# A change to a kernel

A Trainium2 kernel in raw Bass. Each change is traced through the code before it is run; then its result is given, and at the end why.

## The inputs

From the reference program:

~~~python
D_MODEL = 1024
BATCH = 1
SEQ = 512
DEPTH = 1
N_META = 16
ATT_HEADS = 4
ATT_HEAD_DIM = 64
ATT_V_DIM = 2 * ATT_HEAD_DIM
REC_HEADS = 4
REC_DK = 128
REC_DV = 128
ATT_WIDTH = ATT_HEADS * ATT_V_DIM
REC_WIDTH = REC_HEADS * REC_DV
MIX_WIDTH = ATT_WIDTH + REC_WIDTH
COL_SIZES = (
    ATT_HEADS * 2 * ATT_HEAD_DIM,
    ATT_HEADS * 2 * ATT_HEAD_DIM,
    ATT_WIDTH,
    REC_HEADS * REC_DK,
    REC_HEADS * REC_DK,
    REC_WIDTH,
    REC_WIDTH,
)
IN_COLS = sum(COL_SIZES)
SPLIT_POINTS = tuple(int(v) for v in np.cumsum(COL_SIZES)[:-1])
Q_BLOCK = 128
REC_CHUNK = 64
ROPE_THETA = 10000.0
PEER_HEADS = 8
PEER_QUERY_DIM = 256
N_KEYS = 128
N_EXPERTS = N_KEYS * N_KEYS
PEER_TOPK = 16
PEER_BLOCK = 128
EPS = 1e-6
EXPAND = 2
D_MIX = EXPAND * D_MODEL
D_SSD = D_MIX // 2
D_MLA = D_MIX - D_SSD
SSD_HEAD_DIM = 64
SSD_HEADS = D_SSD // SSD_HEAD_DIM
SSD_GROUPS = 2
SSD_HPG = SSD_HEADS // SSD_GROUPS
SSD_STATE = 128
CONV_WIDTH = 4
CHUNK = 128
MLA_HEADS = 8
D_FF = 2816
def setup_inputs(seed=0):
    out = dict(first_inputs(seed))
    for name, value in second_inputs(seed + 1).items():
        if name != "x":
            out[name + "_2"] = value
    return out
def setup_inputs(seed=0):
    import zlib
    import numpy as np
    out = dict(_drawn_inputs(seed))
    spreads = {}
    factors = {'rec_norm_w': 3.631,
     'diff_lambda_k2': 6.195,
     'diff_subln_w': 2.832,
     'final_norm_w': 2.75,
     'norm_ffn1_2': 2.745,
     'conv_b_2': 7.426,
     'd_skip_2': 28.158,
     'ssd_norm_w_2': 9.423,
     'q_norm_w_2': 8.0,
     'kv_norm_w_2': 3.312,
     'mla_norm_w_2': 9.015,
     'norm_ffn2_2': 3.38}
    for name, (base, spread) in spreads.items():
        noise = np.random.default_rng([zlib.crc32(name.encode()), seed]).standard_normal(out[name].shape)
        drawn = base * np.exp(spread * noise) if base else spread * noise
        out[name] = __import__('jax').numpy.asarray(drawn.astype(out[name].dtype))
    for name, factor in factors.items():
        out[name] = (out[name] * factor).astype(out[name].dtype)
    return out
~~~

## The kernel

This version passes the check below. Parts that the changes do not touch are left out, as marked.

~~~python
import math
from contextlib import ExitStack
import concourse.bass as bass
import numpy as np
from concourse import mybir
F32 = mybir.dt.float32
F32R = mybir.dt.float32r
U32 = mybir.dt.uint32
I32 = mybir.dt.int32
ALU = mybir.AluOpType
ACT = mybir.ActivationFunctionType
AX = mybir.AxisListType
P = 128
D = 1024
KC = D // P
T = 512
# ... lines 17 to 20 left out
BANK = 512
# ... lines 22 to 24 left out
AH, AHD, AV = 4, 64, 128
RH, RK = 4, 128
SUB = 16
LAM0 = 0.2
PH, TOPK, NK = 8, 16, 128
# ... lines 30 to 32 left out
SH, SHD, SG, SN = 16, 64, 2, 128
HPG = SH // SG
MH, NOPE, ROPE, MV = 8, 64, 32, 128
QKD = NOPE + ROPE
QL, KVL = 384, 256
class Chain:
    def __init__(self, engine, semaphore, start):
        self.engine, self.semaphore, self.count, self.base = engine, semaphore, start, 0
# ... lines 41 to 62 left out
        self.core, self.name, self.handle = core, name, core.sem(name)
        self.base = core.sems[name][1]
    def at(self, n):
        return self.base + n
    def used(self, n):
        self.core.sems[self.name][1] = self.base + n
NAMES = {}
LIMIT = 229344
# ... lines 71 to 73 left out
def sbuf(nc, ctx, name, shape, dtype=F32):
    return ctx.enter_context(nc.sbuf_tensor(numbered(name), shape, dtype))
class Scratch:
    def __init__(self, nc, offset, end=None):
        self.nc, self.offset, self.end = nc, offset, end
    def sbuf(self, name, shape, dtype=F32):
        made = self.nc.alloc_sbuf_tensor_at(numbered(name), shape, dtype, offset=self.offset)
        self.offset += math.prod(shape[1:]) * 4 + 31 & ~31
        assert self.end is None or self.offset <= self.end, (name, self.offset, self.end)
        return made
# ... lines 84 to 86 left out
    def __init__(self, core, ctx, name, shape, scratch=None):
        def own(part):
            return sbuf(core.nc, ctx, part, shape, F32R) if scratch is None else scratch.sbuf(part, shape, F32R)
        self.high = own(f"{name}_high")
        self.low = own(f"{name}_low")
# ... lines 92 to 95 left out
def norm_to_features(core, x, ident, feat, scale, bias=None, meta=None, rstd_out=None, scratch=None, ahead=None):
# ... lines 97 to 99 left out
    with ExitStack() as ctx:
        def own(name, shape):
            return sbuf(nc, ctx, name, shape) if scratch is None else scratch.sbuf(name, shape)
        sq = own("norm_sq", [P, 2, D])
# ... lines 104 to 106 left out
        full = own("norm_full", [P, 4, T])
        banks = [psum(nc, ctx, f"norm_bank{i}", [P, BANK]) for i in range(7)]
        mbank = psum(nc, ctx, "norm_meta", [P, KC * NM])
        ss_clear, sq_done, sq_dve, ms_ready, rstd_ready, diag_ready, turned, whole, high, low = [
# ... lines 111 to 143 left out
        def _(dve):
# ... lines 145 to 154 left out
            dve.wait_ge(sq_dve.handle, sq_dve.at(n_tiles - SUMS_ACT))
            chain.link(dve.tensor_scalar(rstd[:, 0:n_tiles], ss[:, 0:n_tiles], 1.0 / D, EPS, ALU.mult, ALU.add))
            dve.reciprocal(rstd[:, 0:n_tiles], rstd[:, 0:n_tiles]).then_inc(ms_ready.handle, 1)
            dve.wait_ge(rstd_ready.handle, rstd_ready.at(1))
            for t in range(n_tiles):
                last = dve.tensor_scalar(diag[:, t, :], ident[:, :], rstd[:, t:t + 1], None, ALU.mult)
            last.then_inc(diag_ready.handle, 1)
# ... lines 162 to 168 left out
            for f in range(0 if bias is None else KC + 1):
                if f < KC:
# ... lines 171 to 173 left out
                    dve.tensor_scalar(full[:, f % 4, :], banks[f % 7][:, :], scale[:, f:f + 1], bias[:, f:f + 1],
                                      ALU.mult, ALU.add).then_inc(whole.handle, 1)
# ... lines 176 to 191 left out
        def _(pe):
            pe.wait_ge(diag_ready.handle, diag_ready.at(1))
# ... lines 194 to 209 left out
def load_first(core, t, dram):
    nc = core.nc
    with ExitStack() as ctx:
# ... lines 213 to 218 left out
        dots, exps = core.sem("small_dots"), core.sem("small_exps")
# ... lines 220 to 224 left out
        def _(sp):
# ... lines 226 to 230 left out
            sp.dma_start(t.ffn_norm[:, :], dram["ffn_norm_cols"]).then_inc(loaded, 16)
# ... lines 232 to 242 left out
        def _(dve):
            chain = core.chain(dve, "dve_step")
            dve.wait_ge(loaded, 16 * n_loads)
            for n in range(2):
                last = dve.tensor_tensor_reduce(out=lam_junk[:, n, :], in0=lam_in[:, 2 * n, :], in1=lam_in[:, 2 * n + 1, :],
                                                scale=1.0, scalar=0.0, op0=ALU.mult, op1=ALU.add,
# ... lines 249 to 251 left out
            dve.tensor_tensor(lb_in[:, :, :], lb_in[:, :, :], lb_top[:, :].unsqueeze(1).broadcast_to([P, 2, RH]),
                              ALU.subtract).then_inc(dots, 1)
# ... lines 254 to 262 left out
        def _(act):
            act.wait_ge(c_in, 16)
            act.activation(t.c_col[:, :], t.c_col[:, :], ACT.Silu)
            act.wait_ge(dots, 1)
# ... lines 267 to 277 left out
class Weights:
    RAW = 3
    def __init__(self, core, ctx, name, slabs, rooms=None, ring=2):
# ... lines 281 to 288 left out
        self.high, self.low, self.used = [Signal(core, f"{name}_{n}") for n in ("high", "low", "used")]
# ... lines 290 to 308 left out
    def split_low(self, dve, n):
        size = self.taken(self.slabs[n])
        dve.wait_ge(self.high.handle, self.high.at(n + 1))
        dve.tensor_tensor(self.w.low[:, n % self.RING, 0:size], self.raw[:, n % self.RAW, 0:size],
                          self.w.high[:, n % self.RING, 0:size].bitcast(F32), ALU.subtract).then_inc(self.low.handle, 1)
# ... lines 314 to 317 left out
    def high_first(self, act):
        for n in range(self.RING):
            self.split_high(act, n)
    def low_first(self, dve):
        for n in range(self.RING):
            self.split_low(dve, n)
        self.split = self.RING
# ... lines 325 to 334 left out
def project(core, feat, weights, moves, beside=None, beside_dve=None, before_moves=None, beside_act=None, beside_pe=None,
            banks_used=8):
    nc = core.nc
    BANKS = banks_used
    slabs = weights.slabs
    N = len(slabs)
    with ExitStack() as ctx:
        banks = [psum(nc, ctx, f"proj_bank{i}", [P, BANK]) for i in range(BANKS)]
        out_done, moved = [Signal(core, f"proj_{n}") for n in ("out_done", "moved")]
        low, used, taken = weights.low, weights.used, weights.taken
# ... lines 345 to 432 left out
        turned, swung_done = core.sem("rope_turned"), core.sem("rope_swung")
# ... lines 434 to 480 left out
        project(core, feat, weights, moves, beside, beside_dve, beside_pe=beside_pe, banks_used=6)
def first_attention(core, t, dram):
    nc = core.nc
    scale = AHD ** -0.5
# ... lines 485 to 487 left out
    with ExitStack() as ctx:
# ... lines 489 to 498 left out
        scored, max_ready, exp_done, weighed, turned, turned_moved, summed, out_moved = [
            core.sem(f"att_{n}") for n in ("scored", "max", "exp", "weighed", "turned", "turned_moved", "summed", "out_moved")]
# ... lines 501 to 558 left out
        def move_turned(act, u):
# ... lines 560 to 563 left out
            act.activation(w_meta[:, u % 2, :], meta_turned(u), ACT.Copy).then_inc(turned_moved, 1)
            act.activation(w_turned[:, u % 2, 0:i + 1, :], turn_bank[:, 0:i + 1, :], ACT.Copy).then_inc(turned_moved, 1)
        @block.scalar
        def _(act):
            for u in range(N):
                for half in range(2):
                    act.wait_ge(max_ready, 2 * u + (2 if long(u) else half + 1))
                    if u >= 2:
                        act.wait_ge(weighed, u - 1)
                    for c, (src, at, n) in enumerate(pieces(u, half)):
                        last = act.activation(prob[:, u % 2, half, at:at + n], src, ACT.Exp, bias=stat[:, u % 2, half, 1:2],
                                              scale=scale, accum_out=stat[:, u % 2, half, 2 + c:3 + c])
# ... lines 576 to 580 left out
        def _(dve):
            chain = core.chain(dve, "dve_step")
            dve.wait_ge(mask_in, 16)
            def maxima(u):
                for half in range(2):
                    own = stat[:, u % 2, half, :]
                    dve.wait_ge(scored, 2 * u + (2 if long(u) else half + 1))
# ... lines 588 to 595 left out
                    dve.tensor_scalar(own[:, 1:2], own[:, 0:1], -scale, None, ALU.mult).then_inc(max_ready, 1)
# ... lines 597 to 622 left out
def gated_scan(core, t, dram):
    nc = core.nc
    PARTS = ((0, 1), (3, 4), (6, 7))
    GATES = ((2, 0.5), (5, 1.0), (8, 0.5))
# ... lines 627 to 630 left out
    W = RH * RK
    with ExitStack() as ctx:
# ... lines 633 to 644 left out
        keys = sbuf(nc, ctx, "keys_t", [P, 2, W])
# ... lines 646 to 685 left out
        def _(act):
# ... lines 687 to 698 left out
            def move_gate(u):
                act.wait_ge(gates_done, u + 1)
                act.activation(t.gate[:, u // 2, (u % 2) * BANK:(u % 2 + 1) * BANK], gate_bank[u % 2][:, :], ACT.Copy,
                               scale=GATES[u // 2][1]).then_inc(gates_moved, 1)
            def move_keys(m):
# ... lines 704 to 706 left out
                act.activation(keys[0:size(m), m % 2, :], k_bank[0:size(m), :], ACT.Copy).then_inc(k_moved, 1)
# ... lines 708 to 717 left out
            for n in range(TT):
                act.wait_ge(o_summed, n + 1)
                act.activation(t.rec[:, n, :], gate_bank[n % 2][:, :], ACT.Copy).then_inc(o_moved, 1)
        @block.vector
        def _(dve):
# ... lines 723 to 746 left out
            dve.tensor_tensor(real(kd).rearrange("p h (n s) -> p h n s", s=P),
                              tiles[:, :, :, P - 1:P].broadcast_to([P, RH, TT, P]), tiles, ALU.subtract).then_inc(decays, 1)
            def differences(lv):
# ... lines 750 to 754 left out
                dve.tensor_tensor(side(dst, b, True), side(real(cum), b, True), origin, ALU.subtract).then_inc(diffs, 1)
# ... lines 756 to 878 left out
def first_merge(core, t, dram, w_out, half, room, sq, beside):
    nc = core.nc
    W = 2 * P
    END = 54
    with ExitStack() as ctx:
        feat = room.sbuf("mixed_t", [P, KC, W])
        ss = room.sbuf("head_ss", [P, 2, KC])
        banks = [psum(nc, ctx, f"merge_bank{i}", [P, BANK]) for i in range(4)]
        w_loaded, squared, sums, ms_ready, rstd_ready, gates, scaled, turned, moved, out_done = [
# ... lines 888 to 901 left out
        def _(act):
            for i in range(2):
                if i:
                    act.wait_ge(sums.handle, sums.at(1))
                for part in range(2):
                    act.activation(sq[:, part * BANK:(part + 1) * BANK], part_of(i, part), ACT.Square)\
                       .then_inc(squared.handle, 1)
                beside.weights(act, 2 * i + 2)
            act.activation(t.rg[:, 2 * half:2 * half + 2, :], t.rg[:, 2 * half:2 * half + 2, :], ACT.Silu)\
               .then_inc(gates.handle, 1)
            beside.weights(act, 6)
            act.wait_ge(ms_ready.handle, ms_ready.at(1))
            act.activation(ss[:, :, :], ss[:, :, :], ACT.Sqrt).then_inc(rstd_ready.handle, 1)
            beside.weights(act, 14)
            for g in range(4):
                act.wait_ge(turned.handle, turned.at(g + 1))
                for f in (2 * g, 2 * g + 1):
                    act.activation(feat[:, f, :], banks[g][:, (f % 2) * W:(f % 2 + 1) * W], ACT.Copy,
                                   scale=t.mixed_scale[:, f:f + 1]).then_inc(moved.handle, 1)
# ... lines 921 to 923 left out
        def _(dve):
            chain = core.chain(dve, "dve_step")
            for i in range(2):
                dve.wait_ge(squared.handle, squared.at(2 * i + 2))
                dve.tensor_reduce(ss[:, i, :], sq[:, :].rearrange("p (h v) -> p h v", v=P), AX.X, ALU.add)\
                   .then_inc(sums.handle, 1)
                beside.dots(dve, 2 * i + 3)
            dve.wait_ge(sums.handle, sums.at(2))
            chain.link(dve.tensor_scalar(ss[:, :, :], ss[:, :, :], 1.0 / P, EPS, ALU.mult, ALU.add))
            dve.reciprocal(ss[:, :, :], ss[:, :, :]).then_inc(ms_ready.handle, 1)
            beside.dots(dve, 9)
            dve.wait_ge(rstd_ready.handle, rstd_ready.at(1))
            dve.wait_ge(gates.handle, gates.at(1))
            for i in range(2):
                for part in range(2):
# ... lines 939 to 943 left out
                    else:
                        chain.link(last)
                        dve.tensor_tensor(part_of(i, 1), part_of(i, 1), t.rg[:, 2 * half + i, :], ALU.mult)\
                           .then_inc(scaled.handle, 1)
                beside.dots(dve, 10 + i)
            for u in range(4):
                beside.dots(dve, 18 + 8 * (u + 1) + 1)
                tile, c = 2 * half + u // 2, u % 2
                dve.wait_ge(out_done.handle, out_done.at(u + 1))
                x = t.x[:, tile, c * BANK:(c + 1) * BANK]
                dve.tensor_tensor(x, x, banks[u][:, :], ALU.add)
            beside.dots(dve, END)
        @block.tensor
        def _(pe):
            beside.sums(pe, 12)
            pe.wait_ge(scaled.handle, scaled.at(4))
            for g in range(4):
                for f in (2 * g, 2 * g + 1):
                    for i in range(2):
                        src = part_of(i, f // 4)[:, (f % 4) * P:(f % 4 + 1) * P]
                        at = (f % 2) * W + i * P
                        last = pe.transpose(banks[g][:, at:at + P], src, t.ident[:, :])
                last.then_inc(turned.handle, 1)
                beside.sums(pe, 13 + g)
            beside.sums(pe, 18)
            pe.wait_ge(moved.handle, moved.at(KC))
            if half == 0:
                pe.wait_ge(w_loaded.handle, w_loaded.at(32))
            for u in range(4):
                i, c = u // 2, u % 2
                for k in range(KC):
                    last = pe.matmul(banks[u][:, :], feat[:, k, i * P:(i + 1) * P], w_out[:, c, k, :],
                                     start=(k == 0), stop=(k == KC - 1))
                    if k == KC - 1:
                        last.then_inc(out_done.handle, 1)
                    beside.sums(pe, 18 + 8 * u + k + 1)
            beside.sums(pe, END)
        for s, n in ((w_loaded, 32 * (half == 0)), (squared, 4), (sums, 2), (ms_ready, 1), (rstd_ready, 1), (gates, 1),
# ... lines 982 to 1001 stand in the diff
            sp.dma_start(row_w[:, :], dram["ffn_norm_w"].broadcast_to([P, D])).then_inc(row_in.handle, 16)
            weights.load_first(sp)
            sp.dma_start(keys[:, :, :], dram["peer_subkeys"]).then_inc(keys_in.handle, 16)
        @block.gpsimd
        def _(pool):
            beside.gathers(pool, END)
        @block.scalar
        def _(act):
            act.activation(sq[:, 0, :], t.x[:, first, :], ACT.Square, accum_out=ss[:, 0:1]).then_inc(sq_act.handle, 1)
# ... lines 1011 to 1020 stand in the diff
        def _(dve):
            chain = core.chain(dve, "dve_step")
            dve.tensor_tensor_reduce(out=sq[:, 1, :], in0=t.x[:, first + 1, :], in1=t.x[:, first + 1, :], scale=1.0,
                                     scalar=0.0, op0=ALU.mult, op1=ALU.add, accum_out=ss[:, 1:2]).then_inc(sq_dve.handle, 1)
            beside.dots(dve, 2)
            dve.wait_ge(sq_act.handle, sq_act.at(1))
            dve.wait_ge(sq_dve.handle, sq_dve.at(1))
            chain.link(dve.tensor_scalar(ss[:, :], ss[:, :], 1.0 / D, EPS, ALU.mult, ALU.add))
            dve.reciprocal(ss[:, :], ss[:, :]).then_inc(ms_ready.handle, 1)
            beside.dots(dve, 5)
            dve.wait_ge(rstd_ready.handle, rstd_ready.at(1))
# ... lines 1032 to 1057 stand in the diff
            beside.sums(pe, 6)
            pe.wait_ge(diag_ready.handle, diag_ready.at(1))
            for g in range(4):
                for f in (2 * g, 2 * g + 1):
                    for i in range(2):
                        last = pe.matmul(banks[g][:, f % 2, i * P:(i + 1) * P], t.x[:, first + i, f * P:(f + 1) * P],
                                         diag[:, i, :], start=True, stop=True)
                last.then_inc(turned.handle, 1)
# ... lines 1066 to 1072 stand in the diff
    nc = core.nc
    W = 2 * P
    QB, RING, PACE = 2 * PH, weights.RING, 7
    END = PACE * QB + 8
    with ExitStack() as ctx:
        q_bank = [psum(nc, ctx, f"query_bank{i}", [P, BANK]) for i in range(2)]
        s_bank = [psum(nc, ctx, f"score_bank{i}", [P, TT, NK]) for i in range(2)]
        q_moved, s_done, s_moved = [Signal(core, f"query_{n}") for n in ("moved", "scored", "scores_moved")]
        low, q_done = weights.low, weights.used
        block = ctx.enter_context(nc.Block(no_gpsimd_drain=True))
        @block.sync
        def _(sp):
            if half == 0:
                experts.load(sp, dram)
            for b in range(weights.loaded, QB):
                weights.load(sp, b)
        @block.gpsimd
        def _(pool):
# ... lines 1091 to 1097 stand in the diff
                if b >= 3:
                    act.wait_ge(s_done.handle, s_done.at(b - 2))
                act.activation(query[:, b % 3, :], q_bank[b % 2][:, 0:W], ACT.Copy).then_inc(q_moved.handle, 1)
                if b + RING < QB:
                    weights.split_high(act, b + RING)
                if half == 0 and b == 9:
                    experts.exponentials(act, 0)
# ... lines 1105 to 1111 stand in the diff
                    weights.split_low(dve, b + RING)
                if half == 0 and b >= 5:
                    experts.route(dve, 2)
                beside.dots(dve, PACE * b + 13)
                dve.wait_ge(s_done.handle, s_done.at(b + 1))
                at = 4 * half * PH + b
                dve.tensor_copy(scores[:, at:at + 2 * PH + 1:2 * PH, :], s_bank[b % 2][:, 0:2, :]).then_inc(s_moved.handle, 1)
            beside.dots(dve, END)
        @block.tensor
        def _(pe):
            def score(b):
                pe.wait_ge(q_moved.handle, q_moved.at(b + 1))
                if b >= 2:
                    pe.wait_ge(s_moved.handle, s_moved.at(b - 1))
                for i in range(2):
                    last = pe.matmul(s_bank[b % 2][:, i, :], query[:, b % 3, i * P:(i + 1) * P], keys[:, b, :], start=True,
                                     stop=True)
                last.then_inc(s_done.handle, 1)
            for b in range(QB):
# ... lines 1131 to 1133 left out
                for k in range(KC):
                    chunk = slice(k * P, (k + 1) * P)
                    last = product(pe, q_bank[b % 2][:, 0:W], weights.columns(b, chunk),
# ... lines 1137 to 1140 left out
                    if b and k == 4:
                        if b == 1:
                            pe.wait_ge(keys_in.handle, keys_in.at(16))
# ... lines 1144 to 1148 left out
        for s, n in ((keys_in, 16), (q_moved, QB), (s_done, QB), (s_moved, QB)):
            s.used(n)
        beside.advance(END)
class Alone:
    def gathers(self, pool, k):
        pass
    def dots(self, dve, k):
        pass
# ... lines 1157 to 1162 left out
class Experts:
    RING, UNITS, AHEAD = 6, TT * PH, 2
    SETS = AHEAD + 1
# ... lines 1166 to 1168 left out
    def __init__(self, core, ctx, t, hidden, scores, room):
        self.core, self.t, self.hidden, self.scores = core, t, hidden, scores
# ... lines 1171 to 1173 left out
        self.rows_end = room.offset
# ... lines 1175 to 1178 left out
        self.top = room.sbuf("top", [P, 2, TOPK])
# ... lines 1180 to 1197 left out
        self.dotted, self.diag_ready, self.slot_free, self.added = [
            core.sem(f"slot_{n}") for n in ("dotted", "diag_ready", "free", "added")]
# ... lines 1200 to 1220 left out
    def dots(self, dve, k):
        while self.n_dve < self.upto(k, self.LEAD_DVE):
            n = self.n_dve
            b, tile = n % self.RING, n // SLOTS
            if n == 0:
                self.route(dve, self.AHEAD * TOPK - self.steps_done)
            dve.wait_ge(self.got[b], 16 * (n // self.RING + 1))
            dve.tensor_tensor_reduce(out=self.rows[:, b, 0:D], in0=self.rows[:, b, 0:D], in1=self.hidden[:, tile, :],
                                     scale=1.0, scalar=0.0, op0=ALU.mult, op1=ALU.add,
                                     accum_out=self.hid[:, 0, b:b + 1]).then_inc(self.dotted, 1)
            self.route(dve, 1)
            if tile >= 1 and n % SLOTS == (1 if tile == TT - 1 else 5):
                self.add(dve, tile - 1)
            self.n_dve += 1
# ... lines 1235 to 1238 left out
    def weights(self, act, k):
        chain = self.core.chain(act, "act_step")
        while self.n_act < self.upto(k, self.LEAD_ACT):
# ... lines 1242 to 1249 left out
            chain.link(act.activation(self.hid[:, 2, b:b + 1], self.hid[:, 1, b:b + 1], ACT.Copy,
                                      scale=self.gates[:, unit % self.SETS, n % TOPK:n % TOPK + 1]))
            act.activation(self.diag[:, b, :], self.t.ident[:, :], ACT.Copy, scale=self.hid[:, 2, b:b + 1])\
               .then_inc(self.diag_ready, 1)
# ... lines 1254 to 1261 left out
    def sums(self, pe, k):
        while self.n_pe < self.upto(k, 0):
            n = self.n_pe
            b, tile = n % self.RING, n // SLOTS
            pe.wait_ge(self.diag_ready, n + 1)
# ... lines 1267 to 1284 left out
    def route_unit(self, unit):
        top, top_i, top_f, best, best_i, soft = self.top, self.top_i, self.top_f, self.best, self.best_i, self.soft
        part_i, part_f, hit, key, cand = self.part_i, self.part_f, self.hit, self.key, self.cand
        SETS, AHEAD = self.SETS, self.AHEAD
# ... lines 1289 to 1326 left out
        self.dve.tensor_scalar(soft[:, 0, :], best[:, :], best[:, 0:1], None, ALU.subtract).then_inc(self.logits, 1)
# ... lines 1328 to 1353 left out
        if unit >= SETS:
            self.dve.wait_ge(self.diag_ready, (unit - SETS + 1) * TOPK)
# ... lines 1356 to 1358 left out
def experts_and_feed_forward(core, t, dram, e, feat, rooms, scale_gate, w_gate, w_up, w_down, next_pieces):
    nc = core.nc
    W = 2 * P
# ... lines 1362 to 1378 left out
    full = rooms[0].sbuf("tile_full", [P, 2, 4, P])
# ... lines 1380 to 1385 left out
    with ExitStack() as ctx:
        down = [psum(nc, ctx, f"early_down{u}", [P, BANK]) for u in range(4)]
        g_bank, u_bank = e.y[1][:, 0:BANK], e.y[1][:, BANK:D]
        last_in, sums, means, roots, normed, turn_ready, turned, whole, high, featured = [
            core.sem(f"tile_{n}") for n in ("last_in", "sums", "means", "roots", "normed", "turn_ready", "turned", "whole",
                                            "high", "featured")]
        w_in = [core.sem(f"early_in{i}") for i in range(RAW)]
        w_high, w_low, used, silu_done, act_full, act_high, act_done, summed, scaled, added = [
            core.sem(f"early_{n}") for n in ("high", "low", "used", "silu", "full", "act_high", "act_done", "summed", "scaled",
# ... lines 1395 to 1419 left out
        def _(dve):
            chain = core.chain(dve, "dve_step")
            at = [begin]
            def finish(tile, part):
# ... lines 1424 to 1436 left out
                elif part in (5, 6):
# ... lines 1438 to 1442 left out
                    last.then_inc(whole, 1)
# ... lines 1444 to 1455 left out
            def piece_low(p):
                dve.wait_ge(w_high, p + 1)
                dve.tensor_tensor(w.low[:, p % RING, :], raw[:, p % RAW, :], w.high[:, p % RING, :].bitcast(F32),
                                  ALU.subtract).then_inc(w_low, 1)
# ... lines 1460 to 1462 left out
            for p, (kind, f) in enumerate(order):
                slots_to(FIRST + PACE * (p + 1) + 1)
                if kind == "up":
                    dve.wait_ge(silu_done, f + 1)
                    dve.wait_ge(used, p + 1)
                    dve.tensor_tensor(silu[:, f % 2, :], silu[:, f % 2, :], u_bank[:, 0:W], ALU.mult).then_inc(act_full, 1)
                if p + RING < N:
                    piece_low(p + RING)
                if kind == "up":
                    slots_to(FIRST + PACE * (p + 1) + 2)
                    dve.wait_ge(act_high, f + 1)
                    dve.tensor_tensor(act_t.low[:, f % 2, :], silu[:, f % 2, :], act_t.high[:, f % 2, :].bitcast(F32),
                                      ALU.subtract).then_inc(act_done, 1)
# ... lines 1476 to 1490 left out
        def _(act):
            at = [begin]
            def finish(tile, part):
# ... lines 1494 to 1506 left out
                else:
                    g = part - 4
                    act.wait_ge(whole, 2 * tile + g + 1)
# ... lines 1510 to 1517 left out
            def piece_high(p):
# ... lines 1519 to 1521 left out
                act.activation(w.high[:, p % RING, :], raw[:, p % RAW, :], ACT.Copy).then_inc(w_high, 1)
# ... lines 1523 to 1525 left out
            for p, (kind, f) in enumerate(order):
                slots_to(FIRST + PACE * (p + 1))
                if kind == "gate":
# ... lines 1529 to 1531 left out
                    act.activation(silu[:, f % 2, :], g_bank[:, 0:W], ACT.Silu).then_inc(silu_done, 1)
                if p + RING < N:
                    piece_high(p + RING)
                if kind == "up":
# ... lines 1536 to 1539 left out
                    act.activation(act_t.high[:, f % 2, :], silu[:, f % 2, :], ACT.Copy).then_inc(act_high, 1)
# ... lines 1541 to 1544 left out
        def _(pe):
            at = [begin]
            def finish(tile):
                pe.wait_ge(turn_ready, tile + 1)
                if tile:
                    pe.wait_ge(whole, 2 * tile)
# ... lines 1551 to 1596 left out
        self.block, self.banks, self.feat, self.pieces, self.ready, self.turn = block, banks, feat, pieces, ready, turn
def mixer_out(core, t, ctx, dram, m, a, act_t, weights, gate, scale, shift, feat, pieces, gap, room, head_room):
    nc = core.nc
    n_blocks, low, used = weights.n, weights.low, weights.used
# ... lines 1601 to 1603 left out
    sq = room.sbuf("out_sq", [P, 2, BANK])
# ... lines 1605 to 1607 left out
    full = room.sbuf("out_full", [P, 4, T])
    banks = [psum(nc, ctx, f"out_bank{u}", [P, BANK]) for u in range(2 * TT)]
    summed, scaled, added, squared, means, roots, diags, turned, whole, high, low_done = [
# ... lines 1611 to 1682 left out
    def turn(pe, f):
        pe.wait_ge(whole.handle, whole.at(f - 3))
# ... lines 1685 to 1689 left out
    def _(act):
        act.wait_ge(norm_in, 16)
        for f in range(MF):
            act.wait_ge(mix_turned, f + 1)
            act.activation(act_t.high[:, f, :], banks[6 + f % 2][:, :], ACT.Copy, scale=norm[:, f:f + 1]).then_inc(mix_high, 1)
# ... lines 1695 to 1708 left out
        for n, (first, end) in enumerate(groups):
# ... lines 1710 to 1716 left out
            act.activation(rstd[:, first:end], rstd[:, first:end], ACT.Sqrt).then_inc(roots.handle, 1)
        for f in range(KC):
            act.wait_ge(whole.handle, whole.at(f + 1))
            act.activation(feat.high[:, f, :], full[:, f % 4, :], ACT.Copy).then_inc(high.handle, 1)
    @block.vector
    def _(dve):
# ... lines 1723 to 1725 left out
        for f in range(MF):
            dve.wait_ge(mix_high, f + 1)
            dve.scalar_tensor_tensor(act_t.low[:, f, :], banks[6 + f % 2][:, :], norm[:, f:f + 1],
                                     act_t.high[:, f, :].bitcast(F32), ALU.mult, ALU.subtract).then_inc(mix_low, 1)
# ... lines 1730 to 1744 left out
        for n, (first, end) in enumerate(groups):
            for u in range(2 * first, 2 * end):
# ... lines 1747 to 1750 left out
                dve.tensor_tensor(gated[:, u % 2, :], banks[u][:, :], gate[:, cols], ALU.mult).then_inc(scaled.handle, 1)
# ... lines 1752 to 1754 left out
            dve.wait_ge(squared.handle, squared.at(2 * end))
# ... lines 1756 to 1763 left out
        for f in range(KC + 1):
            if f < KC:
# ... lines 1766 to 1768 left out
                dve.tensor_scalar(full[:, f % 4, :], banks[f % 4][:, :], scale[:, f:f + 1], shift[:, f:f + 1],
                                  ALU.mult, ALU.add).then_inc(whole.handle, 1)
            if f >= 1:
                dve.wait_ge(high.handle, high.at(f))
                dve.tensor_tensor(feat.low[:, f - 1, :], full[:, (f - 1) % 4, :], feat.high[:, f - 1, :].bitcast(F32),
                                  ALU.subtract).then_inc(low_done.handle, 1)
# ... lines 1775 to 1777 left out
class Pieces:
    RING = 4
    def __init__(self, core, ctx, sources, raw=None):
# ... lines 1781 to 1788 left out
    def place(self, core, ctx, scratch=None):
# ... lines 1790 to 1801 left out
    def low(self, dve, p):
        dve.wait_ge(self.high_done.handle, self.high_done.at(p + 1))
        dve.tensor_tensor(self.w.low[:, p % self.RING, :], self.raw[:, p % self.RING, :],
                          self.w.high[:, p % self.RING, :].bitcast(F32), ALU.subtract).then_inc(self.low_done.handle, 1)
# ... lines 1806 to 1808 left out
    def high_first(self, act):
        for p in range(self.RING):
            self.high(act, p)
    def low_first(self, dve):
        for p in range(self.RING):
            self.low(dve, p)
# ... lines 1815 to 1824 left out
class LastRows:
# ... lines 1826 to 1828 left out
        self.sq = room.sbuf("rows_sq", [P, 2, BANK])
# ... lines 1830 to 1854 left out
    def scale(self, dve, tile):
# ... lines 1856 to 1867 left out
def swiglu(core, t, gate, feat=None, first=0, pieces=None, joined=None, room=None, rows=None):
    nc = core.nc
    tiles = range(first, TT)
    W, UNITS = len(tiles) * P, 2 * len(tiles)
    with ExitStack() as ctx:
# ... lines 1873 to 1879 left out
        DOWN, R, SHARED = 2 * FB, Pieces.RING, max(0, UNITS - 4)
# ... lines 1881 to 1888 left out
        banks = down_bank + (g_bank + u_bank)[0:SHARED]
# ... lines 1890 to 1949 left out
        def _(act):
            if joined is None:
                pieces.high_first(act)
            for f in range(FB):
# ... lines 1954 to 1956 left out
                act.activation(silu[:, f % 2, :], g_bank[f % 2][:, 0:W], ACT.Silu).then_inc(silu_done.handle, 1)
                pieces.high(act, 2 * f + R)
                act.wait_ge(act_full.handle, act_full.at(f + 1))
                act.activation(act_t.high[:, f, :], silu[:, f % 2, :], ACT.Copy).then_inc(act_high.handle, 1)
# ... lines 1961 to 1966 left out
        def _(dve):
            if joined is None:
                pieces.low_first(dve)
            for f in range(FB):
# ... lines 1971 to 1976 left out
                dve.tensor_tensor(act_t.low[:, f, :], silu[:, f % 2, :], act_t.high[:, f, :].bitcast(F32),
                                  ALU.subtract).then_inc(act_done.handle, 1)
# ... lines 1979 to 1981 left out
            for u in range(UNITS):
# ... lines 1983 to 1987 left out
                dve.tensor_tensor(gated[:, u % 2, :], banks[u][:, :], gate[:, cols], ALU.mult).then_inc(scaled.handle, 1)
# ... lines 1989 to 2037 left out
        for dst, at, width in ((m.z, 0, BANK), (m.z, BANK, BANK), (m.latent, 0, QL), (m.latent, QL, KVL)):
# ... lines 2039 to 2116 left out
def ssd_prepare(core, t, dram, m):
    nc = core.nc
    XB = 8
    with ExitStack() as ctx:
# ... lines 2121 to 2125 left out
        sq = sbuf(nc, ctx, "lat_sq", [P, QL])
        squared = core.sem("lat_squared")
        bank = [psum(nc, ctx, f"prep_bank{i}", [P, BANK]) for i in range(4)]
        row_bank = [psum(nc, ctx, f"row_bank{i}", [P, TT, P]) for i in range(2)]
        small = psum(nc, ctx, "prep_small", [P, TT, 2, SH])
        consts, turned, moved_act, small_done, cb_done, cb_moved, rows_done, rows_used = [
            core.sem(f"prep_{n}") for n in ("consts", "turned", "moved_act", "small", "cb", "cb_moved", "rows",
# ... lines 2133 to 2176 left out
        def _(dve):
# ... lines 2178 to 2180 left out
            dve.tensor_copy(a_tok[:, :, :, :], small[:, :, :, :]).then_inc(small_moved, 1)
# ... lines 2182 to 2202 left out
            dve.tensor_tensor(to_end[:, :, :], a_last[:, :, :], a_tok[:, :, 1, :], ALU.subtract).then_inc(ends, 1)
# ... lines 2204 to 2212 left out
        def move(act, b):
# ... lines 2214 to 2216 left out
            act.activation(dst, src, ACT.Copy).then_inc(moved_act, 1)
# ... lines 2218 to 2236 left out
def ssd_chunks(core, t, dram, m, a):
    nc = core.nc
    G = HPG * SHD
    with ExitStack() as ctx:
# ... lines 2241 to 2279 left out
        def _(act):
# ... lines 2281 to 2284 left out
            act.activation(a.w_q_high[:, :, :], a.w_q[:, :, :], ACT.Copy).then_inc(a.w_q_split, 1)
# ... lines 2286 to 2324 left out
def mla_projection(core, t, dram, m, a):
# ... lines 2326 to 2328 left out
    with ExitStack() as ctx:
# ... lines 2330 to 2338 left out
        bank = [psum(nc, ctx, f"mla_bank{i}", [P, BANK]) for i in range(8)]
        k_in, v_in, turned, high, low, split_high, split_low, projected, proj_moved = [
            core.sem(f"mla_{n}") for n in ("k_in", "v_in", "turned", "high", "low", "split_high", "split_low", "projected",
                                           "proj_moved")]
# ... lines 2343 to 2352 left out
        def _(act):
            act.wait_ge(a.loads, 48)
            for f in range(NB):
                act.wait_ge(turned, f + 1)
                act.activation(lat.high[:, f, :], bank[f][:, :], ACT.Copy, scale=lat_norm[:, f:f + 1]).then_inc(high, 1)
            act.wait_ge(k_in, 16)
            act.activation(w_k[0][:, :, :], w_k_raw[:, :, :], ACT.Copy).then_inc(split_high, 1)
            for u, (kind, i, c) in enumerate(units):
                if u == 3:
                    act.wait_ge(v_in, 16)
                    act.activation(w_v[0][:, :, :, :], w_v_raw[:, :, :, :], ACT.Copy).then_inc(split_high, 1)
                act.wait_ge(projected, u + 1)
                if kind == "q":
                    act.activation(a.q[:, i, :], bank[u % 5][0:QKD, :], ACT.Copy).then_inc(proj_moved, 1)
                elif kind == "k":
                    act.activation(a.k[0:NOPE, i, :], bank[u % 5][0:NOPE, :], ACT.Copy).then_inc(proj_moved, 1)
                else:
                    act.activation(a.v[:, i, c * BANK:(c + 1) * BANK], bank[u % 5][:, :], ACT.Copy).then_inc(proj_moved, 1)
        @block.vector
        def _(dve):
# ... lines 2373 to 2375 left out
            for f in range(NB):
                dve.wait_ge(high, f + 1)
                dve.scalar_tensor_tensor(lat.low[:, f, :], bank[f][:, :], lat_norm[:, f:f + 1],
                                         lat.high[:, f, :].bitcast(F32), ALU.mult, ALU.subtract).then_inc(low, 1)
# ... lines 2380 to 2443 left out
def mla_attention(core, t, dram, m, a, ahead):
    nc = core.nc
    scale = 1.0 / math.sqrt(QKD)
# ... lines 2447 to 2449 left out
    with ExitStack() as ctx:
# ... lines 2451 to 2453 left out
        H = D // SG
        sq = m.z[:, 0, 0:H]
# ... lines 2456 to 2462 left out
        group_squared, mask_in, scored, max_ready, exp_done, turned, turned_moved, summed, out_moved = [
            core.sem(f"mat_{n}") for n in ("group_squared", "mask_in", "scored", "max", "exp", "turned", "turned_moved", "summed", "out_moved")]
# ... lines 2465 to 2539 left out
        def _(dve):
# ... lines 2541 to 2550 left out
            for u, (h, i) in enumerate(units):
# ... lines 2552 to 2556 left out
                dve.tensor_scalar(stat[:, u % SR, 1:2], stat[:, u % SR, 0:1], -scale, None, ALU.mult).then_inc(max_ready, 1)
# ... lines 2558 to 2568 left out
def second_mixer_and_feed_forward(core, t, dram, out):
# ... lines 2570 to 2572 left out
    with ExitStack() as outer:
# ... lines 2574 to 2614 left out
        with ExitStack() as mla:
# ... lines 2616 to 2621 left out
            top = LIMIT - 4 * TT * D
# ... lines 2623 to 2633 left out
        feat = Parts(core, outer, "ffn_feat", [P, KC, T], late)
        joined = mixer_out(core, t, outer, dram, m, a, mixed_feat, weights, t.gate[:, 1, :], t.scale[:, 2, :],
                           t.shift[:, 2, :], feat, pieces,
                           Scratch(nc, nc.sbuf_base, parts_at), Scratch(nc, top, LIMIT), Scratch(nc, start, z_end))
        rows = LastRows(core, t, Scratch(nc, mixed_at, mixed_at + 32 * KC * T), dram["norm_final_2"], out)
# ... lines 2639 to 2641 left out
def build(nc, dram, out):
    NAMES.clear()
    with ExitStack() as ctx:
        core = Core(nc, ctx)
# ... lines 2646 to 2648 left out
        t.scale = sbuf(nc, ctx, "mod_scale", [P, 3, KC])
        t.shift = sbuf(nc, ctx, "mod_shift", [P, 3, KC])
        t.gate = sbuf(nc, ctx, "mod_gate", [P, 3, D])
        t.ffn_norm = sbuf(nc, ctx, "ffn_norm", [P, KC])
        feat = Parts(core, ctx, "peer_feat", [P, KC, T], Scratch(nc, LIMIT - 8 * KC * T, LIMIT))
        with ExitStack() as first:
# ... lines 2655 to 2672 left out
            tables = Scratch(nc, LIMIT - 4 * (P + 2 * NT) - 64, LIMIT)
# ... lines 2674 to 2676 left out
            with ExitStack() as proj:
# ... lines 2678 to 2680 left out
                norm_to_features(core, t.x, t.ident, token_feat, t.mix_norm, meta=t.meta[:, :],
                                 scratch=Scratch(nc, fm_at, fm_at + 4 * 16 * NT), ahead=weights)
# ... lines 2683 to 2691 left out
            top = LIMIT - 8 * KC * T
            hidden_at = top - 4 * TT * D
            one = Scratch(nc, low, mixed_at)
            scores = one.sbuf("scores", [P, TT * 2 * PH, NK])
            rows_at = one.offset
            e = Experts(core, first, t, Scratch(nc, hidden_at, top).sbuf("hidden", [P, TT, D]), scores, one)
            e.table = dram["peer_table"]
            w_out = Scratch(nc, top, LIMIT).sbuf("w_out", [P, 2, KC, BANK])
            merge_sq_at = hidden_at + 4 * (TT - 1) * D
            def half_of(half, beside):
                first_merge(core, t, dram, w_out, half, Scratch(nc, behind, hidden_at),
                            Scratch(nc, merge_sq_at, top).sbuf("head_sq", [P, D]), beside)
                if half == 0:
                    room = Scratch(nc, rows_at, e.rows_end)
                    small = Scratch(nc, behind, hidden_at)
                else:
                    room = Scratch(nc, top, LIMIT)
                    small = Scratch(nc, mixed_at, hidden_at)
                half_feat = Parts(core, first, "half_feat", [P, KC, 2 * P], room)
                row_w = (room if half == 0 else small).sbuf("ffn_norm_row", [P, D])
                keys = small.sbuf("subkeys", [P, 2 * PH, NK])
                query = small.sbuf("query", [P, 3, 2 * P])
# ... lines 2714 to 2722 stand in the diff
            ffn1 = dram["ffn1_w_gate_2"], dram["ffn1_w_up_2"], dram["ffn1_w_down_2"][0]
            rooms = [Scratch(nc, mixed_at, hidden_at), Scratch(nc, low, low + 4 * TT * PH * NK),
                     Scratch(nc, hidden_at, hidden_at + 4 * 2 * D)]
            pieces = Pieces(core, ctx, feed_forward_pieces(*ffn1),
                            Scratch(nc, hidden_at - 16 * D, hidden_at).sbuf("piece_raw", [P, Pieces.RING, D]))
            experts_and_feed_forward(core, t, dram, e, feat, rooms, t.gate[:, 0, :], *ffn1, pieces)
        swiglu(core, t, t.gate[:, 0, :], feat=feat, first=2, pieces=pieces)
        core.start_over()
        second_mixer_and_feed_forward(core, t, dram, out)
def constants():
    i = np.arange(P)
    out = {"ident": np.eye(P, dtype=np.float32)}
    out["causal"] = np.where(i[None, :] <= i[:, None], 0.0, NEG).astype(np.float32)
    turn = np.zeros((P, P), np.float32)
    for d in range(P):
        base, r = d // AHD * AHD, d % AHD
# ... lines 2739 to 2770 left out
def lay_out(inputs):
# ... lines 2772 to 2790 left out
    small = np.zeros((D, P), np.float32)
    small[:, 0:SH], small[:, NOPE:QKD] = dt, rope
    a["w_small"] = feature_blocks(small)
# ... lines 2794 to 2815 left out
    dram = {}
    for name, a in arrays.items():
        dram[name] = nc.dram_tensor(f"in_{name}", a.shape, mybir.dt.from_np(a.dtype), kind="ExternalInput").ap()
# ... lines 2819 to 2822 left out
~~~

## The check

Each version is built for the chip and then run in the instruction-level simulator with its race detector on. The run must end, and the outputs must be finite and agree with the reference within bounds. A version can fail by a data race, a semaphore race, a deadlock, NaN or inf, wrong values, a read of memory that it has not written, or a refusal by the build. The simulator fills memory that was never written with NaN and refuses most reads of bytes that still belong to an earlier tile.

## Change 1, to the kernel above

~~~diff
--- before.py
+++ after.py
@@ -982,20 +982,19 @@
                      (scaled, 4), (turned, 4), (moved, KC), (out_done, 4)):
             s.used(n)
         beside.advance(END)
-def peer_features(core, t, dram, half, feat, room, hidden, row_w, beside, weights, keys, keys_in):
+def peer_features(core, t, dram, half, feat, sq_room, room, hidden, row_w, beside, weights, keys, keys_in):
     nc = core.nc
     W = 2 * P
     END = 18
     first = 2 * half
     with ExitStack() as ctx:
-        sq = room.sbuf("peer_sq", [P, 2, D])
+        sq = sq_room.sbuf("peer_sq", [P, 2, D])
         ss = room.sbuf("peer_ss", [P, 2])
         diag = room.sbuf("peer_diag", [P, 2, P])
-        full = room.sbuf("peer_full", [P, 2, 2, W])
         banks = [psum(nc, ctx, f"peer_bank{i}", [P, 2, W]) for i in range(4)]
-        row_in, sq_act, sq_dve, ms_ready, rstd_ready, diag_ready, turned, whole, high, low = [
+        row_in, sq_act, sq_dve, ms_ready, rstd_ready, diag_ready, turned, high = [
             Signal(core, f"peer_{n}") for n in ("row_in", "sq_act", "sq_dve", "ms_ready", "rstd_ready", "diag_ready2", "turned",
-                                                "whole", "high", "low")]
+                                                "high")]
         block = ctx.enter_context(nc.Block(no_gpsimd_drain=True))
         @block.sync
         def _(sp):
@@ -1011,10 +1010,14 @@
             beside.weights(act, 3)
             act.wait_ge(ms_ready.handle, ms_ready.at(1))
             act.activation(ss[:, :], ss[:, :], ACT.Sqrt).then_inc(rstd_ready.handle, 1)
+            if half == 0:
+                weights.high_first(act)
             beside.weights(act, 8)
             for g in range(4):
-                act.wait_ge(whole.handle, whole.at(g + 1))
-                act.activation(feat.high[:, 2 * g:2 * g + 2, :], full[:, g % 2, :, :], ACT.Copy).then_inc(high.handle, 1)
+                act.wait_ge(turned.handle, turned.at(g + 1))
+                for f in (2 * g, 2 * g + 1):
+                    act.activation(feat.high[:, f, :], banks[g][:, f % 2, :], ACT.Copy, scale=t.ffn_norm[:, f:f + 1])\
+                       .then_inc(high.handle, 1)
                 beside.weights(act, 9 + 2 * g)
             beside.weights(act, END)
         @block.vector
@@ -1032,26 +1035,18 @@
             for i in range(2):
                 last = dve.tensor_scalar(diag[:, i, :], t.ident[:, :], ss[:, i:i + 1], None, ALU.mult)
             last.then_inc(diag_ready.handle, 1)
+            beside.dots(dve, 8)
+            for f in range(KC):
+                dve.wait_ge(high.handle, high.at(f + 1))
+                dve.scalar_tensor_tensor(feat.low[:, f, :], banks[f // 2][:, f % 2, :], t.ffn_norm[:, f:f + 1],
+                                         feat.high[:, f, :].bitcast(F32), ALU.mult, ALU.subtract)
+                beside.dots(dve, 9 + f)
+            if half == 0:
+                weights.low_first(dve)
             dve.wait_ge(row_in.handle, row_in.at(16))
             for i in range(2):
                 dve.scalar_tensor_tensor(hidden[:, first + i, :], t.x[:, first + i, :], ss[:, i:i + 1], row_w[:, :],
                                          ALU.mult, ALU.mult)
-                beside.dots(dve, 7 + i)
-            for g in range(5):
-                if g < 4:
-                    dve.wait_ge(turned.handle, turned.at(g + 1))
-                    if g >= 2:
-                        dve.wait_ge(low.handle, low.at(g - 1))
-                    for f in (2 * g, 2 * g + 1):
-                        last = dve.tensor_scalar(full[:, g % 2, f % 2, :], banks[g][:, f % 2, :], t.ffn_norm[:, f:f + 1], None,
-                                                 ALU.mult)
-                    last.then_inc(whole.handle, 1)
-                if g >= 1:
-                    two = slice(2 * g - 2, 2 * g)
-                    dve.wait_ge(high.handle, high.at(g))
-                    dve.tensor_tensor(feat.low[:, two, :], full[:, (g - 1) % 2, :, :], feat.high[:, two, :].bitcast(F32),
-                                      ALU.subtract).then_inc(low.handle, 1)
-                beside.dots(dve, 9 + 2 * g)
             beside.dots(dve, END)
         @block.tensor
         def _(pe):
@@ -1066,7 +1061,7 @@
                 beside.sums(pe, 7 + g)
             beside.sums(pe, END)
         for s, n in ((row_in, 16), (sq_act, 1), (sq_dve, 1), (ms_ready, 1), (rstd_ready, 1), (diag_ready, 1),
-                     (turned, 4), (whole, 4), (high, 4), (low, 4)):
+                     (turned, 4), (high, KC)):
             s.used(n)
         beside.advance(END)
 def peer_scores(core, t, dram, half, feat, weights, keys, keys_in, query, scores, beside, experts):
@@ -1091,7 +1086,8 @@
             beside.gathers(pool, END)
         @block.scalar
         def _(act):
-            weights.high_first(act)
+            if half:
+                weights.high_first(act)
             for b in range(QB):
                 beside.weights(act, PACE * b + 8)
                 act.wait_ge(q_done.handle, q_done.at(b + 1))
@@ -1105,7 +1101,8 @@
             beside.weights(act, END)
         @block.vector
         def _(dve):
-            weights.low_first(dve)
+            if half:
+                weights.low_first(dve)
             for b in range(QB):
                 beside.dots(dve, PACE * b + 9)
                 if b + RING < QB:
@@ -2714,9 +2711,12 @@
                 slabs = [feature_slab(dram["peer_w_query"], b, [(0, 2 * P)], b) for b in range(2 * PH)]
                 raw_room = room if half == 0 else small
                 weights = Weights(core, first, "query", slabs, (raw_room, room))
-                norm_room = Scratch(nc, room.offset - 4 * 4 * D, room.end)
+                if half == 0:
+                    sq_room, norm_room = Scratch(nc, hidden_at + 4 * 2 * D, top), small
+                else:
+                    sq_room = norm_room = Scratch(nc, room.offset - 4 * 4 * D, room.end)
                 keys_in = Signal(core, "keys_in")
-                peer_features(core, t, dram, half, half_feat, norm_room, e.hidden, row_w, beside, weights, keys, keys_in)
+                peer_features(core, t, dram, half, half_feat, sq_room, norm_room, e.hidden, row_w, beside, weights, keys, keys_in)
                 peer_scores(core, t, dram, half, half_feat, weights, keys, keys_in, query, scores, beside, e)
             half_of(0, Alone())
             half_of(1, e)
~~~

### Trace

1. The diff, hunk by hunk.
 - Signature and allocations: `sq` moves to a new `sq_room`; `full` goes; the signals `whole` and `low` go; `high` stays.
 - Scalar queue: `weights.high_first(act)` added when `half == 0`. The copy loop now waits `turned`, reads `banks[g]` in PSUM, and increments `high` once per f.
 - Vector queue: the `full` loop is replaced by eight `scalar_tensor_tensor` instructions that read `banks[f // 2]`. `weights.low_first(dve)` is added for half 0. The `hidden` writes move later, and the `beside.dots` arguments change.
 - Bookkeeping: `(high, KC)` replaces the three counts of 4.
 - `peer_scores`: `high_first` and `low_first` run only when `half` is 1.
 - Caller: for half 0, `sq_room` is `Scratch(nc, hidden_at + 4 * 2 * D, top)` and `norm_room` is `small`; for half 1 both are the old overlay.

2. Does `sq` fit, and does it hit live data? `top` is 229344 - 32768 = 196576, and `hidden_at` is 196576 - 16384 = 180192. The new room starts at 188384 and has 8192 bytes. `sq` is 2 × 1024 × 4 = 8192 bytes, so it ends exactly at `top` and the assert `self.offset <= self.end` holds. `w_out` begins at `top`, so it is untouched. In half 0 the `hidden` writes go to tiles `first + i` = 0 and 1, at bytes 180192 to 188383. `sq` covers tiles 2 and 3, which half 1 writes later through `hidden`. `head_sq` lies at tile 3, but in the separate `first_merge` stage. No overlap inside this stage.

3. Do `ss` and `diag` fit in `small`? They add 32 + 1024 bytes after `keys` (8192) and `query` (3072). The definition of `behind` is left out, so the total cannot be formed; growth is about 1 KiB. Their writers are in this block: the accumulators write both `ss` columns before `sq_act` and `sq_dve` pass, and DVE writes `diag` before `diag_ready`.

4. Can the early weight split overwrite the norm scratch? The old overlay started 16384 bytes before `room.offset`, so it lay on the tail of what was allocated in `room` last, where the weight parts go. In half 0 `sq`, `ss` and `diag` have left that overlay, and `full` no longer exists. In half 1 the overlay remains, and the split remains in `peer_scores` behind `if half:`. The placement and the guard match.

5. Do the split's waits close in half 0? SP issues `weights.load_first(sp)` in this block with no dependence on ACT that is printed. ACT then runs `high_first` for n = 0 and 1. DVE runs `split_low` with `self.high.at(n + 1)`, values 1 and 2. `self.split = self.RING` is set once per half. In `peer_scores`, b = 0 continues with `b + RING` = 2, so the numbering goes on without a repeat. The body of `split_high` is left out. The order ACT `high_first`, then `turned`, then DVE `high`, then `low_first` has no cycle: PE needs only `diag_ready`, which DVE issues before these waits.

6. Do the removed signals leave a wait behind? `whole` and `low` of `peer_features` have no waiter left. `high` receives two increments in each of four groups, 8 in all, and `used` records `KC` = 8. `feat.low` now ends without an increment, and its reader is PE in the next block; `hidden` likewise carries no increment. `weights.low` is a different signal and stays.

7. Do the slot calls cycle in half 1? ACT reaches `weights(act, 9)` after high values 1 and 2, and DVE reaches `dots(9)` after high value 1. For the middle group, `weights(act, 11)` comes after high value 4, and DVE's f = 2 needs 3 before `dots(11)`. For the last, `weights(act, 15)` follows high value 8, and f = 6 needs 7 before `dots(15)`. So each ACT call has its `high` increments ahead of it. PE calls `sums(pe, 7 + g)` with needs 7 to 10, which are behind those. The leads `LEAD_DVE` and `LEAD_ACT` are left out; the printed order shows no cycle.

8. Are the new operands legal? The ACT Copy with a `[P, 1]` scale from PSUM into `feat.high` has the form of `mla_projection`. The new DVE instruction has one PSUM tensor input, one SBUF tensor input and a pointer scalar, which is within the one-PSUM-input rule of the Trainium skill's page "PSUM — Partial Sum Buffer". `t.ffn_norm` is filled in `load_first`. Per element, high is the rounded value of bank × scale and low is the same product minus high, as before in meaning.

9. Who touches which bank, and when? `banks[i]` has shape `[P, 2, W]` with W = 256: 2 × 256 × 4 = 2048 bytes, one whole PSUM bank holding two values of f. PE increments `turned` after both, so PE has left `banks[g]`. For g = 0, ACT reads `banks[0][:, 0, :]` and increments `high` to 1. It then goes straight to `banks[0][:, 1, :]`, since nothing between the two f waits. DVE at f = 0 waits only for `high.at(1)` and then reads `banks[0][:, 0, :]`.

10. Does anything order DVE's f = 0 read against ACT's f = 1 read? ACT's second instruction has no wait on DVE, and DVE's wait value is 1, not 2. They can run together in bank 0 on the same 128 partitions. Columns 0 to 255 against 256 to 511 do not help. The Trainium skill's page on PSUM says a different address in the same bank and quadrant still collides, that ScalarE read with VectorE read raised the error on every execute, and that disjoint columns made no difference.

11. Does the same recur later? For g = 1 DVE's f = 2 needs high 3 while ACT reads f = 3 from `banks[1]`; the same holds for g = 2 and 3. For odd f DVE needs 2g + 2, and ACT is then past that bank, so only even f is exposed. The old loop let DVE alone read `banks[g]` and sent ACT to `full` in SBUF. In `mla_projection`, which also reads each bank from both engines, one bank holds one f, so ACT's next f is in another bank.

12. Weighing. Space, split order, slot calls and signal counts show no failure in the printed lines, apart from the unseen `behind`. The first fault met is the pair of accesses to `banks[0]` in half 0: ACT at f = 1 and DVE at f = 0, unordered. The values would be right if the check ignored two reads of one bank, so the remaining doubt is whether the detector counts a pair of reads. The forecast is a PSUM bank conflict between ACT and DVE in `peer_features`.

Verdict before the run: it fails with a data race (chance of passing: 36 in 100).

### Result

The version failed with a data race.

~~~text
PsumBankConflict: PSUM bank conflict (core 0): DVE READ(peer_bank0) and the earlier Activation READ(peer_bank0) both use PSUM bank 4, partitions 0-31, and nothing orders them: the earlier instruction is Activation instruction #207 and engine DVE is only synchronized with Activation instructions through #206.
Prior Instruction I-3919 : ACT Activation out=[dt.float32r@half_feat_high_3887_set+256:[[2048, 128], [1, 256]]] in=[dt.float32@peer_bank0_set+256:[[512, 128], [1, 256]], 0, dt.float32@ffn_norm_set+1:[[8, 128], [1, 1]], 0] func=ActivationFunctionType.Copy  update:S[peer_high]++1
Current Instruction I-3941 : DVE TensorScalarPtr wait:S[peer_high]>=1 out=[dt.float32r@half_feat_low_3888_set:[[2048, 128], [1, 256]]] in=[dt.float32@peer_bank0_set:[[512, 128], [1, 256]], dt.float32@ffn_norm_set:[[8, 128], [1, 1]], dt.float32@half_feat_high_3887_set:[[2048, 128], [1, 256]]] op0=AluOpType.mult reverse0=False op1=AluOpType.subtract reverse1=False apply_transpose=False is_tensor_scalar_addr=False is_scalar_tensor_tensor=True is_tensor_tensor_scan=False negate_second_output=False 
~~~

## Trying a fix

Steps 9 to 11 found it: Activation #207 reads `peer_bank0_set+256`, while DVE, released by `S[peer_high]>=1` and ordered only through #206, reads the same bank 4. DVE must wait for both `high` increments of each pair; delaying DVE covers all four banks without a new signal.

~~~diff
--- before.py
+++ after.py
@@ -1038,5 +1038,5 @@
             beside.dots(dve, 8)
             for f in range(KC):
-                dve.wait_ge(high.handle, high.at(f + 1))
+                dve.wait_ge(high.handle, high.at(f // 2 * 2 + 2))
                 dve.scalar_tensor_tensor(feat.low[:, f, :], banks[f // 2][:, f % 2, :], t.ffn_norm[:, f:f + 1],
                                          feat.high[:, f, :].bitcast(F32), ALU.mult, ALU.subtract)
~~~

The waits become 2, 2, 4, 4, 6, 6, 8, 8, so ACT has finished both reads of a bank before DVE starts. `high` still ends at `KC`. No `weights` call stands between the two increments of a pair, so no new cycle over slots appears. The remaining risk is a hidden fault in the early split or in the room of `small`, whose size rests on left-out lines; it looks moderate to low. Chance of passing: 86 in 100.

The patched version passed the check.

The run confirms that pairing DVE's waits with both `high` increments removes the conflict and that no further fault stops the check; the patched version was not run on a chip. The patch cures the fault. It gives up only DVE's start on an even f while ACT still reads that bank, the overlap that had to go. The early split and the direct PSUM reads stay.

## Why change 1 failed

Two engines that use one PSUM bank in the same quadrant of 32 partitions must be ordered, even for two reads. The rule comes from the message, and the Trainium skill's PSUM page says the same. Before the change only DVE read `banks[g]`; ACT read `full` in SBUF.

A run on a chip can go wrong: that page measured `PSUM_COLLISION` and mostly wrong read data for overlapping ScalarE and VectorE reads, disjoint columns included. This kernel on a chip: not run.

The trace in hindsight. The cause was reached; steps 9 and 10 decided it and hold. Step 11 recounts it for the later groups.

The result settles step 12's doubt whether a pair of reads counts. The message's wait `S[peer_high]>=1` points to half 0, as step 12 forecast: `used` moves the base of `high` on by `KC` = 8 after half 0, so the same wait in half 1 would be for 9. Step 3 left `behind` open, step 5 the body of `split_high`, step 7 the leads; step 4's placement of the weight parts was a guess. The patched version keeps those lines and passes, so none of them fails the check.

To carry over. When a change lets two engines use one PSUM bank in the same quadrant, reads included, work out which pieces share the bank. Then check that a wait on one engine or the other orders every pair of their accesses to it, not only those to the same piece.
